# A change to a kernel

A Trainium2 kernel in raw Bass. Each change is traced through the code before it is run; then its result is given, and at the end why.

## The inputs

From the reference program:

~~~python
D_MODEL = 1024
BATCH = 1
SEQ = 128
DEPTH = 2
DEC_BATCH = 1
DEC_SEQ = 512
PAST_LEN = 128
GRID_W = 64
HEAD_DIM = 64
N_HEADS = D_MODEL // HEAD_DIM
H_RET = N_HEADS // 2
H_NA = N_HEADS - H_RET
RET_DK = HEAD_DIM
RET_DV = HEAD_DIM
RET_CHUNK = 128
WIN_R = 8
WIN_C = 16
NA_QB = 16
NA_KBW = NA_QB + WIN_C
NA_NCB = GRID_W // NA_QB
MLA_HEADS = N_HEADS
MLA_Q_LORA = 384
MLA_KV_LORA = 256
MLA_NOPE = 64
MLA_ROPE = 32
MLA_V = 64
MLA_SCALE = (MLA_NOPE + MLA_ROPE) ** -0.5
ROPE_BASE = 10000.0
D_FF = 4 * D_MODEL
Q_BLOCK = 128
N_A_LAYERS = (DEPTH + 1) // 2
N_C_LAYERS = DEPTH // 2
EPS = 1e-6
NEG_INF = -1e30
AC_IN = 2 * H_RET * RET_DK + 2 * H_RET * RET_DV + 3 * H_NA * HEAD_DIM
AC_OUT = H_RET * RET_DV + H_NA * HEAD_DIM
C_IN = MLA_Q_LORA + MLA_KV_LORA + MLA_ROPE
kernel_name = 'hybrid_retention_na_mla_flow_step'
~~~

The reference program's inputs, by name, type and shape:

~~~text
x_prompt: float32 [1, 128, 1024]
x_sample: float32 [1, 512, 1024]
state_ret_fwd: float32 [1, 1, 8, 64, 64]
state_ret_bwd: float32 [1, 1, 8, 64, 64]
cache_na_k: float32 [1, 1, 8, 128, 64]
cache_na_v: float32 [1, 1, 8, 128, 64]
cache_mla_ckv: float32 [1, 1, 128, 256]
cache_mla_kpe: float32 [1, 1, 128, 32]
c: float32 [1, 1024]
c_ctx: float32 [1024]
w_ada: float32 [2, 1024, 6144]
b_ada: float32 [2, 6144]
norm_gains: float32 [2, 4, 1024]
w_mlp_in: float32 [2, 1024, 4096]
w_mlp_out: float32 [2, 4096, 1024]
w_in_ac: float32 [1, 1024, 3584]
w_out_ac: float32 [1, 1024, 1024]
ret_decay_fwd: float32 [1, 8]
ret_decay_bwd: float32 [1, 8]
na_rpb: float32 [1, 8, 15, 31]
w_in_c: float32 [1, 1024, 672]
mla_q_norm: float32 [1, 384]
mla_kv_norm: float32 [1, 256]
w_uq: float32 [1, 384, 1536]
w_uk: float32 [1, 256, 1024]
w_uv: float32 [1, 256, 1024]
w_out_c: float32 [1, 1024, 1024]
~~~

## The kernel

This version passes the check below. Parts that the changes do not touch are left out, as marked.

~~~python
from contextlib import ExitStack
import concourse.bass as bass
from concourse import mybir
F32 = mybir.dt.float32
F32R = mybir.dt.float32r
ALU = mybir.AluOpType
ACT = mybir.ActivationFunctionType
AX = mybir.AxisListType
P = 128
D = 1024
KD = D // P
TL, TC = 512, 128
T = TL + TC
NP = 128
HALF = T // 2
ROWS, GRID_W = 8, 64
BLK = P // ROWS
NB = TL // P
HD = 64
NH = 8
NH_MLA = 16
KW = 32
NKEY = KW * ROWS
RPB_R, RPB_C = 15, 31
KQ, KKV = 3, 2
ROPE = 32
DFF = 4096
CH = 8
NCH = DFF // (CH * P)
EPS = 1e-6
MLA_SCALE = 96 ** -0.5
# ... lines 32 to 38 left out
NORMS = (("in0", 0), ("y0a", KD), ("in0m", KD), ("y0m", KD), ("in1", KD), ("cq", KQ), ("ckv", KKV),
# ... lines 40 to 54 left out
SECOND = {"out0": (2, 3, 4, 5, 6, 7, 0, 1), "down03": (2, 3, 4, 5, 6, 7, 0, 1), "in_c": (3, 4, 5, 1, 0, 2),
          "out1": (2, 3, 4, 5, 6, 7, 0, 1), "down13": (3, 4, 5, 6, 7, 2, 1, 0)}
# ... lines 57 to 59 left out
UQ_UNITS = tuple((kind, n) for n in range(4) for kind in "np") + tuple(("n", n) for n in range(4, 8))
def first_of(table):
    out, at = {}, 0
# ... lines 63 to 106 left out
    slots, before, after = [], [], []
    free, last = {}, -1
# ... lines 109 to 139 left out
NORM_AT = first_of(NORMS)
NORM_NO = {name: n for n, (name, _) in enumerate(NORMS)}
NORM_K = dict(NORMS)
DIRECT = {name: 2 if name[0] == "y" else 3 for name, _ in NORMS}
ADD_AT = {name: sum(max(0, k - DIRECT[m]) for m, k in NORMS[:n]) for n, (name, _) in enumerate(NORMS)}
# ... lines 145 to 152 left out
SLOT, BEFORE, SPLIT_AFTER = split_plan()
BY_HAND = tuple(range(PIECE_AT["out0"] + 2)) + (PIECE_AT["out1"], PIECE_AT["out1"] + 1) \
    + tuple(PIECE_AT["in_c"] + j for j in range(3, 7))
EVAC = evacuations()
# ... lines 157 to 173 left out
OPS = 2 * KD
IN_C = (3, 4, 5, 0, 1, 2)
GROUPS = tuple((0, j) for j in range(4, 12)) + tuple((1, j) for j in range(12))
# ... lines 177 to 179 left out
V_BANKS = (4, 3, 5, 6, 7)
# ... lines 181 to 186 left out
def ada_plan(layer):
    n, end = OPS * (G_AC if layer == 0 else G_MLP0), OPS * (G_MLP0 if layer == 0 else G_ALL)
# ... lines 189 to 191 left out
    for at, (name, u) in enumerate(units):
        count = min(rate.get(name, 4 + 2 * (name[0] == "d")), end - n)
# ... lines 194 to 202 left out
def build(nc, i, o):
    top = ExitStack()
    with top:
# ... lines 206 to 209 left out
        def lay(offset, *rows):
            with ExitStack() as s:
                if offset:
                    sb(f"pad{len(pads)}", [P, offset * 256], stack=s)
                    pads.append(offset)
                return [sb(name, shape, dt, s) for name, shape, dt in rows]
        pads = []
        ps = top.enter_context(nc.psum_tensor("ps", [P, 8, 512], F32))
# ... lines 218 to 223 left out
        def pair(g, rows=slice(0, P)):
            b = first_bank(g)
            return ps[rows, b:b + 2, 0:HALF]
        def single(g, rows=slice(0, P)):
            return ps[rows, first_bank(g), 0:HALF]
        def half(s):
            return slice(HALF * s, HALF * (s + 1))
        def two(ap):
            return ap.rearrange("p (n c) -> p n c", n=2)
        xT = sb("xT", [P, KD, T])
        ident = sb("ident", [P, P])
        ones = sb("ones", [P, P])
# ... lines 236 to 242 left out
        rstd = sb("rstd", [P, T])
        rs = sb("rs", [P, 2, 6])
        eps = sb("eps", [P, 1])
        sq = sb("sq", [P, 2, T])
        lgp, vmean, smean = sb("lgp", [P, 2, PAIRS]), sb("vmean", [P, 5, NH]), sb("smean", [P, NH])
        nt = sb("nt", [P, 2, T])
# ... lines 249 to 269 left out
        bias, mask, pA, pTA, kpast, vpast, nvs, smA, gnr = lay(
# ... lines 271 to 286 left out
        [plain_a] = lay(55, ("plain_a", [P, 2, T], F32))
        [plain_b] = lay(103, ("plain_b", [P, 2, T], F32))
        [kmas] = lay(134, ("kmas", [P, T + NP], F32))
        [cT] = lay(40, ("cT", [P, 6, T], F32))
        pastc, rt = lay(60, ("pastc", [P, 288], F32), ("rt", [P, 2, T], F32))
        [tokc] = lay(126, ("tokc", [P, 288], F32))
        cq_hi, cq_lo = lay(88, ("cq_hi", [P, KQ, T], F32R), ("cq_lo", [P, KQ, T], F32R))
        wx_hi, wx_lo = lay(110, ("wx_hi", [P, EXTRA, PIECE], F32R), ("wx_lo", [P, EXTRA, PIECE], F32R))
        w3_hi, w3_lo = lay(8, ("w3_hi", [P, 2, PIECE], F32R), ("w3_lo", [P, 2, PIECE], F32R))
        wm_hi, wm_lo = lay(0, ("wm_hi", [P, 5, PIECE], F32R), ("wm_lo", [P, 5, PIECE], F32R))
        pT, qB = lay(112, ("pT", [P, P_RING, TL], F32), ("qB", [P, 2, 2, TL], F32))
# ... lines 298 to 300 left out
        peak = [w_lo[:, side[e], T:T + 104] for e in range(2)]
        peak_past = [w_lo[:, side[e], T + 104:T + 112] for e in range(2)]
        peak_ctx, ident_r = w_lo[:, side[0], 752:864], w_lo[:, side[0], 896:1024]
        part_a = [nt[:, 1, 0:TL], rstd[:, 0:TL]]
# ... lines 305 to 312 stand in the diff
        csil_zero = sem("csil_zero")
        decay_in, dist_in = sem("decay_in"), sem("dist_in")
        w_in = [sem(f"w_in{n}") for n in range(STAGE)]
# ... lines 316 to 318 left out
        stored = sem("stored")
        w_hi_done, w_lo_done = sem("w_hi_done"), sem("w_lo_done")
        unit_done, act_evac, dve_evac = sem("unit_done"), sem("act_evac"), sem("dve_evac")
# ... lines 322 to 327 left out
        sq_done, added, sums_done, root_done, rs_ready, rstd_done = [
            [sem(f"{n}{s}") for s in range(2)]
            for n in ("sq_done", "added", "sums_done", "root_done", "rs_ready", "rstd_done")]
        x_done, h_full, h_hi_done, h_lo_done = [
            [sem(f"{n}{s}") for s in range(2)] for n in ("x_done", "h_full", "h_hi_done", "h_lo_done")]
# ... lines 333 to 357 left out
        y_t, y_out, gy_done, xN_first, xN_done = [sem(n) for n in ("y_t", "y_out", "gy_done", "xN_first", "xN_done")]
        class Chain:
            def __init__(self, engine, name):
                self.engine, self.sem, self.n, self.at = engine, sem(name), 0, 0
            def link(self, instruction):
                self.n += 1
                instruction.then_inc(self.sem, 1)
                self.engine.wait_ge(self.sem, self.at + self.n)
# ... lines 366 to 400 left out
        def spread(name, s):
            bank = {"ckv": 7 - s, "in0m": 7, "in1m": 7, "in1": 7 - 3 * s}.get(name, 4 + s)
            return ps[:, bank, 0:HALF]
# ... lines 404 to 433 left out
        def act_split(act, n):
            if n >= PIECE_AT["end"]:
                return
            width = piece_width(n)
            act.wait_ge(w_in[n % STAGE], 16 * loads_until(n))
            if BEFORE[n] is not None:
                used, count = piece_done(BEFORE[n])
                act.wait_ge(used, count)
            nc.scalar.activation(hi_place(n)[:, 0:width], stage[:, n % STAGE, 0:width], ACT.Copy)\
                .then_inc(w_hi_done, 1)
        def dve_split(dve, n):
            if n >= PIECE_AT["end"]:
                return
            width = piece_width(n)
            dve.wait_ge(w_hi_done, n + 1)
            nc.vector.tensor_tensor(lo_place(n)[:, 0:width], stage[:, n % STAGE, 0:width],
                                    hi_place(n)[:, 0:width].bitcast(F32), ALU.subtract).then_inc(w_lo_done, 1)
        def split_after(g):
            return [n for n in range(PIECE_AT["end"]) if SPLIT_AFTER[n] == g and n not in BY_HAND]
# ... lines 453 to 457 left out
            return (rt, rt_b)[g // 2][:, g % 2, :]
        def plain_place(g):
            return (plain_a, plain_b)[g // 2][:, g % 2, :]
# ... lines 461 to 472 stand in the diff
            return two(dback[:]) if h >= 3 else sq[:, :, 0:512]
# ... lines 474 to 479 stand in the diff
                n = PIECE_AT[name] + j
                src = piece_source(name, j)
                if n >= STAGE:
                    sp.wait_ge(w_lo_done, n - STAGE + 1)
                dst = stage[:, n % STAGE, 0:piece_width(n)].rearrange("p (k m) -> p k m", k=src.shape[1])
                sp.dma_start(dst, src).then_inc(w_in[n % STAGE], 16)
            def load_queries(j):
# ... lines 487 to 490 left out
                for e in range(2):
                    kind, at = UQ_UNITS[2 * j + e]
                    for k in range(KQ):
                        src = heads[:, k, 2 * at:2 * at + 2, 0:64] if kind == "n" else heads[:, k, 4 * at:4 * at + 4, 64:96]
                        to = dst[:, k, e, :].rearrange("p (h c) -> p h c", c=64 if kind == "n" else ROPE)
                        load = sp.dma_start(to, src)
                        load.then_inc(w_in[n % STAGE], 16)
            def turned_query(g):
                sp.wait_ge(q_turned, g + 1)
                for a in range(4):
                    rows = slice(ROPE * a, ROPE * (a + 1))
                    sp.dma_start(qm[64:96, 4 * g + a, :], turned_place(g)[rows]).then_inc(qrope_done, 16)
                    sp.dma_start(qm[96:P, 4 * g + a, :], plain_place(g)[rows]).then_inc(qrope_done, 16)
# ... lines 504 to 506 left out
            def load_slab(m):
# ... lines 508 to 511 left out
                src = i["w_ada"][layer].rearrange("(k p) m -> p k m", p=P)
                sp.dma_start(slab_place(m), src[:, k:k + SLAB_K, GRP * group:GRP * (group + 1)])\
                    .then_inc(slab_in[m % 2], 16)
            def load_mlp(layer):
                ops, _ = ADA[layer]
                for name, _ in mlp_stages(layer):
                    for j in range(dict(PIECES)[name]):
                        load_piece(name, j)
                        n, count = ops.get((name, j), (0, 0)) if j < 8 else (0, 0)
# ... lines 521 to 525 left out
            def table_rows():
                rpb = i["na_rpb"][0]
                at = rpb[:, ROWS - 1:ROWS, 0:1]
                src = bass.AP(at.tensor, at.offset, [[RPB_R * RPB_C, NH], [-RPB_C, ROWS], [1, ROWS * RPB_C]])
                sp.dma_start(rpb_rows[:], src).then_inc(rpb_in, 16)
            sp.dma_start(ident[:], i["c_ident"]).then_inc(const_in, 16)
# ... lines 532 to 578 left out
            sp.dma_start(o["new_na_v"][0, 0].rearrange("h t d -> t h d"),
                         nv[:, NB, :].rearrange("p (h d) -> p h d", h=NH)).then_inc(stored, 16)
# ... lines 581 to 583 left out
            sp.dma_start(o["new_na_k"][0, 0].rearrange("h t d -> t h d"), nkt[:]).then_inc(stored, 16)
            sp.wait_ge(ret_out, PAIRS)
            sp.dma_start(o["new_ret_fwd"][0, 0].rearrange("h k v -> k h v"), fin[0:64]).then_inc(stored, 16)
            sp.dma_start(o["new_ret_bwd"][0, 0].rearrange("h k v -> k h v"), fin[64:P]).then_inc(stored, 16)
# ... lines 588 to 591 left out
            sp.wait_ge(stored, 16 * 4)
# ... lines 593 to 617 left out
            sp.wait_ge(tok_out, 1)
            sp.dma_start(o["new_mla_ckv"][0, 0], tokc[:, 0:256]).then_inc(stored, 16)
            sp.dma_start(o["new_mla_kpe"][0, 0], tokc[:, 256:288]).then_inc(stored, 16)
# ... lines 621 to 633 stand in the diff
            def free_pair(g):
                if g == UNIT_AT["uq"] + 2:
                    return
                back = 3 if UNIT_AT["uq"] + 3 <= g < UNIT_AT["out1"] else 2
                if g >= back:
                    a, d = EVAC[g - back]
                    if a:
                        pe.wait_ge(act_evac, a)
                    if d:
                        pe.wait_ge(dve_evac, d)
# ... lines 644 to 699 left out
            def sum_squares(name, s):
                at, n, out = NORM_AT[name], NORM_K[name], sums_at(name, s)
                pe.wait_ge(sq_done[s], at + 1)
                if n > 3:
                    pe.wait_ge(added[s], ADD_AT[name] + n - DIRECT[name])
                mm(out, ones[:], rstd[:, half(s)], start=True, stop=False)
                for k in range(max(1, n - DIRECT[name] + 1), n):
                    pe.wait_ge(sq_done[s], at + k + 1)
                    last = mm(out, ones[:], sq[:, k % 2, half(s)], start=False, stop=k == n - 1)
                last.then_inc(sums_done[s], 1)
# ... lines 710 to 727 left out
            nc.tensor.transpose(ps[:, 4, 0:VROWS], vrow[:], ident[0:VROWS, 0:VROWS]).then_inc(rows_t, 1)
            nc.tensor.transpose(ps[:, 5, 0:96], brow[:], ident[0:96, 0:96]).then_inc(rows_t, 1)
# ... lines 730 to 744 left out
            def spread_rows(s):
                pe.wait_ge(rs_ready[s], 1)
                out = spread("in0", s)
                cols = (slice(0, 40), slice(40, 64))[s]
# ... lines 749 to 810 left out
            def ret_scores(m, kt):
                if m or kt > 1:
                    pe.wait_ge(sd_done, NB * m + kt - 1)
                for e in range(2):
                    rows = slice(64 * e, 64 * e + 64)
# ... lines 816 to 818 left out
            def ret_context(m):
                if m:
                    pe.wait_ge(ret_out, m)
                for e in range(2):
                    rows = slice(64 * e, 64 * e + 64)
# ... lines 824 to 832 left out
            def ret_end(m):
                pe.wait_ge(qe_done, m + 1)
                pe.wait_ge(state_done, 1)
                for s in range(2):
                    for e in range(2):
                        rows = slice(64 * e, 64 * e + 64)
# ... lines 839 to 887 left out
            def na_scores(t):
# ... lines 889 to 891 left out
                for e in range(2):
                    rows, out = slice(64 * e, 64 * e + 64), ps[:, 2 * (t % 2) + e, :]
# ... lines 894 to 898 left out
                if b < NB:
                    for e in range(2):
                        rows, out = slice(64 * e, 64 * e + 64), ps[:, 2 * (t % 2) + e, :]
# ... lines 902 to 913 left out
            def na_values(t):
# ... lines 915 to 920 left out
                if b < NB:
                    first, second = [(nv[:, 0], nv[:, 1]), (nvs[:, 0], nvs[:, 1]), (nvs[:, 1], nvs[:, 2]),
# ... lines 923 to 930 left out
                for n, (pair_m, block) in enumerate(gn_blocks(t)):
                    for e in range(2):
                        root = gnr[:, 5 * pair_m + block, e:e + 1].to_broadcast([P, HD])
# ... lines 934 to 960 left out
            def sums_beside(y_name, x_name, s, last_sums, at):
                return {0: {3: lambda: sum_squares(y_name, s)},
                        last_sums: {6: lambda: sum_squares(x_name, s)}}.get(at)
            def project_out(layer):
# ... lines 965 to 967 left out
                x_hi, x_lo = (o_hi, o_lo) if layer else (h2_hi, h2_lo)
                if layer:
                    unit_pair(name, 0, KD, P, x_hi, x_lo, ready)
# ... lines 971 to 976 stand in the diff
                for name, c in mlp_stages(layer):
                    s = unit_tile(name, 0)[1] if c == 0 else None
                    for u in range(16 if c == NCH - 1 and name[0] == "d" else 8):
                        at = u + 8 * (name[0] == "d")
# ... lines 981 to 983 left out
                        else:
                            def ready(k, j):
                                pe.wait_ge(h2_lo_done, base + k + 1)
                            after = sums_beside(y_name, x_name, 1, 7, at) if s == 0 else None
# ... lines 988 to 995 stand in the diff
                        base += CH
            def ada_beside(layer, name, u):
                _, steps = ADA[layer]
# ... lines 999 to 1005 left out
            def past_keys():
                pe.wait_ge(mla_in, 16 * 3)
                for k in range(KKV):
                    nc.tensor.transpose(ps[:, 6, P * k:P * (k + 1)], pastc[:, P * k:P * (k + 1)], ident[:])
                nc.tensor.transpose(ps[0:ROPE, 7, 0:P], pastc[:, 256:288], ident[:]).then_inc(pc_t, 1)
            def query_sums():
                pe.wait_ge(pc_out, 1)
                sum_squares("cq", 0)
# ... lines 1014 to 1083 left out
            for j in range(12):
# ... lines 1085 to 1087 left out
                if j == 2:
                    pe.wait_ge(act_evac, EVAC[UNIT_AT["uk"] + 7][0])
# ... lines 1090 to 1130 left out
            def context_values(g):
# ... lines 1132 to 1134 left out
                for left in (True, False):
                    for pp in range(2):
                        cols = slice(P * (2 * (g % 2) + pp), P * (2 * (g % 2) + pp + 1))
                        for e in range(2):
                            h = 4 * g + 2 * pp + e
                            v = vm[:, 5, HD * h:HD * (h + 1)] if left else ones[:, 0:HD]
                            bank = 5 - g // 2 if left else 6 + g // 2
# ... lines 1142 to 1207 left out
                        values(p, i // 2 - 2)
                        values(p, i // 2 - 1)
            values(MLA_PAIRS - 1, 4)
# ... lines 1211 to 1227 stand in the diff
            f = nc.scalar.activation
            def square(name, s, k, src):
                no = NORM_NO[name]
                if k == 0 and no > 1:
                    act.wait_ge(sums_done[s], no - 1)
                if k >= 3:
                    act.wait_ge(added[s], ADD_AT[name] + k - 2)
                dst = sq[:, k % 2, half(s)] if k else rstd[:, half(s)]
                f(dst, src, ACT.Square).then_inc(sq_done[s], 1)
            def square_root(name, s, features):
                no = NORM_NO[name]
                act.wait_ge(sums_done[s], no)
                f(spread(name, s), sums_at(name, s), ACT.Sqrt, scale=1.0 / features, bias=eps[:])\
                    .then_inc(root_done[s], 1)
            def operand(name, s, k):
                layer, which, shift = MODULATED[name]
                place, out = norm_place(name, s, k), hA_hi if name == "in0" else hM_hi
# ... lines 1245 to 1249 left out
                if name not in AFFINE_NO:
                    for a, b, g in HALVES[1]:
                        last = f(out[:, k, a:b], place[:, a - HALF:b - HALF], ACT.Identity,
                                 bias=mod[:, layer, 8 * shift + k, g:g + 1])
                    last.then_inc(h_hi_done[1], 1)
                    return
                for a, b, g in HALVES[1]:
                    part = place[:, a - HALF:b - HALF]
                    last = f(part, part, ACT.Identity, scale=coef[:, layer, which, k, g:g + 1],
                             bias=mod[:, layer, 8 * shift + k, g:g + 1])
                last.then_inc(affine_done, 1)
                act.wait_ge(affine_done, KD * AFFINE_NO[name] + k + 1)
                f(out[:, k, half(1)], place, ACT.Copy).then_inc(h_hi_done[1], 1)
            def y_square(name, stage, u):
                j, s = unit_tile(stage, u)
                act.wait_ge(dve_evac, EVAC[UNIT_AT[stage] + u][1])
                square(name, s, u % 8, yT[:, j, half(s)])
            def x_square(name, s, r, k):
                act.wait_ge(x_done[s], KD * r + k + 1)
# ... lines 1269 to 1284 left out
            f(cexp[:], vecT[:, ROW_C:ROW_C + 16], ACT.Exp, scale=-1.0).then_inc(c_exp, 1)
# ... lines 1286 to 1288 left out
            def token_roots(s):
                cols = (slice(0, NB), slice(NB, NB + 1))[s]
                f(rs[:, 0, cols], rs[:, 1, cols], ACT.Sqrt, scale=1.0 / D, bias=eps[:]).then_inc(root_done[s], 1)
# ... lines 1292 to 1311 left out
            def row_copy(p, bank):
                act.wait_ge(ada_red, p + 1)
                f(ada_rows[p], ps[:, bank, :], ACT.Copy).then_inc(row_out, 1)
            for j in range(20):
# ... lines 1316 to 1318 left out
                dst, scale = ((oT, 1.0), (kT, HD ** -0.5), (gate, 1.0), (oT[:, 4:KD], HD ** -0.5), (kn, 1.0))[j // 4]
# ... lines 1320 to 1323 left out
                if j in GATE_AT:
                    m = GATE_AT.index(j)
                    act.wait_ge(act_evac, EVAC[8 + m][0])
# ... lines 1327 to 1411 left out
            def gn_root_step():
                act.wait_ge(gn_var, PAIRS)
                f(gnr[:, 0:5 * PAIRS, :].rearrange("p n h -> p (n h)"), ps[:, 6, 448:448 + 10 * PAIRS], ACT.Sqrt, bias=eps[:]).then_inc(gn_root, 1)
# ... lines 1415 to 1449 left out
            def up(name, u, v):
                g, (j, s) = UNIT_AT[name] + u, unit_tile(name, u)
                cols = slice(0, T) if s is None else half(s)
# ... lines 1453 to 1457 left out
                else:
                    f(r32[:, v % 2, cols], single(g), ACT.Relu).then_inc(act_evac, 1)
                act.wait_ge(act_evac, EVAC[g][0])
                if s == 0:
                    f(s2[:, v % 2, cols], r32[:, v % 2, cols], ACT.Square)
                f(h2_hi[:, j, cols], r32[:, v % 2, cols], ACT.Square).then_inc(h2_hi_done, 1)
            def project_out(layer):
                name, y_name, x_name = f"out{layer}", f"y{layer}a", f"in{layer}m"
                for u in range(16):
# ... lines 1467 to 1472 left out
                    f(yT[:, j, half(s)], single(g), ACT.Copy).then_inc(act_evac, 1)
# ... lines 1474 to 1476 left out
                if ("copy", name, u) in steps:
                    row_copy(steps["copy", name, u], 6)
            def gated_tile(j):
# ... lines 1480 to 1485 stand in the diff
                    early = c == 0 and unit_tile(name, 0)[1] == 0
                    for u in range(16 if c == NCH - 1 and name[0] == "d" else 8):
                        at = u + 8 * (name[0] == "d")
                        final = c == NCH - 1 and name[0] == "d"
# ... lines 1490 to 1494 left out
                        elif final and u == 8:
                            square_root("y1m", 0, D)
# ... lines 1497 to 1503 left out
                            v += 1
                        elif c == 0:
                            g, (j, s) = UNIT_AT[name] + u, unit_tile(name, u)
# ... lines 1507 to 1512 stand in the diff
                        if early:
                            squares_beside(x_name, 1, 2 * layer, at, RES16)
                            operands_beside(x_name, 1, at, MOD16)
# ... lines 1516 to 1526 left out
            def latents(u):
# ... lines 1528 to 1531 left out
                f(cT[0:m, j, half(s)], single(g, slice(0, m)), ACT.Copy).then_inc(act_evac, 1)
                if j < KQ:
                    act.wait_ge(act_evac, EVAC[g][0])
                    square("cq", s, (u - 3) % 3, cT[:, j, half(s)])
                elif u >= 9 and j != 5:
                    act.wait_ge(act_evac, EVAC[g][0])
                    square("ckv", 1, u - 9, cT[:, j, half(1)])
            def query_high(s):
                for k in range(KQ):
                    act.wait_ge(cn_full, KQ * s + k + 1)
                    f(cq_hi[:, k, half(s)], nt[:, k % 2, half(s)], ACT.Copy).then_inc(cn_hi, 1)
# ... lines 1543 to 1581 left out
            act.wait_ge(act_evac, EVAC[UNIT_AT["in_c"] + 11][0])
            f(kmas[64:96, TL + NP:T + NP], cT[0:ROPE, 5, TL:T], ACT.Copy).then_inc(km_rope, 1)
            for u, (kind, n) in enumerate(UQ_UNITS):
# ... lines 1585 to 1591 left out
                else:
                    for e in range(2):
                        last = f(two(qm[0:64, 2 * n + e, :]), pair(g, slice(64 * e, 64 * e + 64)), ACT.Copy,
                                 scale=MLA_SCALE)
# ... lines 1596 to 1606 left out
            for m in range(8):
# ... lines 1608 to 1610 left out
                for s in range(2):
                    src = ps[64 * s:64 * s + 64, first_bank(g):first_bank(g) + 2, 0:384]
# ... lines 1613 to 1662 left out
            f(ident_r, ident[:], ACT.Copy).then_inc(pe_rows, 1)
# ... lines 1664 to 1674 left out
            act.wait_ge(stored, 16 * 6)
# ... lines 1676 to 1694 left out
                        for n in range(2):
                            act_split(act, PIECE_AT["out1"] + n)
            pair_high(MLA_PAIRS - 2)
# ... lines 1698 to 1708 stand in the diff
            link = chain.link
            tt, ts, stt = nc.vector.tensor_tensor, nc.vector.tensor_scalar, nc.vector.scalar_tensor_tensor
            def root(name, s):
                no = NORM_NO[name]
                dve.wait_ge(root_done[s], no + 1)
                nc.vector.reciprocal(spread(name, s), spread(name, s)).then_inc(rstd_done[s], 1)
            def residual(name, layer, which, r, s, k):
                first, cols = KD * r, half(s)
                dve.wait_ge(rstd_done[s], NORM_NO[name] + 1)
                if k >= 4:
                    dve.wait_ge(x_done[s], first + k - 3)
                place = norm_place(name, s, k)
                for a, b, g in HALVES[s]:
                    part = slice(a - HALF * s, b - HALF * s)
                    last = stt(place[:, part], yT[:, k, a:b], coef[:, layer, which, k, g:g + 1],
                               spread(name, s)[:, part], ALU.mult, ALU.mult)
                link(last)
                tt(xT[:, k, cols], xT[:, k, cols], place, ALU.add).then_inc(x_done[s], 1)
            def modulate(name, s, k):
                layer, which, _ = MODULATED[name]
                dve.wait_ge(rstd_done[s], NORM_NO[name] + 1)
                if k >= 4:
                    dve.wait_ge(h_lo_done[s], KD * MOD_NO[name] + k - 3)
                place, x = norm_place(name, s, k), xT[:, k, half(s)]
# ... lines 1733 to 1739 left out
                else:
                    last = tt(place, x, spread(name, 1), ALU.mult)
                last.then_inc(h_full[s], 1)
            def low(name, s, k):
                layer, _, shift = MODULATED[name]
                dve.wait_ge(h_hi_done[s], KD * MOD_NO[name] + k + 1)
                place, (hi, lo) = norm_place(name, s, k), (hA_hi, hA_lo) if name == "in0" else (hM_hi, hM_lo)
                hi, lo = hi[:, k, half(s)].bitcast(F32), lo[:, k, half(s)]
                if s == 0:
                    last = stt(lo, place, mod[:, layer, 8 * shift + k, 0:1], hi, ALU.add, ALU.subtract)
                elif name not in AFFINE_NO:
                    for a, b, g in HALVES[1]:
                        part = slice(a - HALF, b - HALF)
                        last = stt(lo[:, part], place[:, part], mod[:, layer, 8 * shift + k, g:g + 1], hi[:, part],
                                   ALU.add, ALU.subtract)
                else:
                    last = tt(lo, place, hi, ALU.subtract)
                last.then_inc(h_lo_done[s], 1)
            def last_tile(k):
# ... lines 1759 to 1766 stand in the diff
                    for g in range(2):
                        gain = vecT[:, ROW_GAIN + 32 * layer + 8 * which:ROW_GAIN + 32 * layer + 8 * which + 8]
                        m = mod[:, layer, 8 * part:8 * part + 8, g]
                        last = stt(coef[:, layer, which, :, g], m, 1.0 if which in (A1, A2) else 0.0, gain,
                                   ALU.add, ALU.mult)
                    link(last)
            def first_columns():
                dve.wait_ge(mod_t, 1)
                cols = ps[:, 1, :].rearrange("p (n j c) -> p j n c", n=4, j=4)
                for g in range(2):
                    last = tt(mod[:, 0, 0:16, g].rearrange("p (j n) -> p j n", j=4), cols[:, :, :, g],
                              badaT[:, 0, 0:16].rearrange("p (j n) -> p j n", j=4), ALU.add)
# ... lines 1779 to 1781 left out
            def mod_pair(p, bank):
                layer, first = GROUPS[2 * p]
                dve.wait_ge(row_t, p + 1)
                cols = ps[:, bank, :].rearrange("p (j c) -> p j c", j=4)
# ... lines 1786 to 1822 left out
            def turned_out(j):
                b, g = j // 2, j % 2
                dve.wait_ge(x_t, j + 1)
                src, tiles = ps[:, 4 + (j if j < 8 else j + 2) % 4, :], slice(4 * g, 4 * g + 4)
# ... lines 1827 to 1832 left out
            def token_roots(s):
                cols = (slice(0, NB), slice(NB, NB + 1))[s]
                dve.wait_ge(root_done[s], 1)
                nc.vector.reciprocal(rs[:, 0, cols], rs[:, 0, cols]).then_inc(rs_ready[s], 1)
# ... lines 1837 to 1879 left out
            def decay_end():
# ... lines 1881 to 1891 left out
                for e in range(2):
                    rows = slice(64 * e, 64 * e + 64)
# ... lines 1894 to 1920 left out
            def centred(dst, src, mean):
                src, dst = [x.rearrange("p (h d) -> p h d", d=HD) for x in (src, dst)]
# ... lines 1923 to 1958 left out
            for b in range(5):
                src = ps[:, V_BANKS[b], :]
# ... lines 1961 to 2249 left out
            def late_sums(p, e, which):
                n = CTX + 10 * p + 6 + e
                if which == 0:
# ... lines 2253 to 2255 left out
                    tt(part_b[e], pT[:, n % P_RING, :], pT[:, (n + 2) % P_RING, :], ALU.add).then_inc(sum_b, 1)
# ... lines 2257 to 2259 left out
                tt(part_b[e], part_b[e], part_a[e], ALU.add).then_inc(sum_b, 1)
            def inverse(bank, c):
                cols = slice(P * c, P * (c + 1))
# ... lines 2263 to 2305 left out
                    late_sums(MLA_PAIRS - 1, e, which)
            dve.wait_ge(m_sum, MLA_PAIRS)
            for c in range(4):
                inverse(6, c)
# ... lines 2310 to 2323 stand in the diff
            nc.gpsimd.memset(cwide[:], 0.0).then_inc(csil_zero, 1)
            nc.gpsimd.memset(ones[:], 1.0).then_inc(filled, 1)
            nc.gpsimd.memset(eps[:], EPS).then_inc(filled, 1)
            nc.gpsimd.memset(gnb[:], 0.0).then_inc(filled, 1)
            pool.wait_ge(filled, 3)
            nc.gpsimd.memset(gnb[0:64, 0:64], 1.0 / HD).then_inc(filled, 1)
            nc.gpsimd.memset(gnb[64:P, 64:P], 1.0 / HD).then_inc(filled, 1)
            def add_square(name, s, k):
                if not 1 <= k <= NORM_K[name] - DIRECT[name]:
                    return
                pool.wait_ge(sq_done[s], NORM_AT[name] + k + 1)
                if k > 1:
                    pool.wait_ge(added[s], ADD_AT[name] + k - 1)
                sub(rstd[:, half(s)], rstd[:, half(s)], sq[:, k % 2, half(s)], ALU.add).then_inc(added[s], 1)
            def decay_product(h):
# ... lines 2339 to 2342 left out
                sub(diagonal, diagonal, ident[:, None, :].to_broadcast([P, 2, P]), ALU.add).then_inc(d_used, 1)
            decay_product(3)
            pool.wait_ge(v_done, 8)
            nc.gpsimd.memset(bias[:], 0.0).then_inc(bias_zero, 1)
# ... lines 2347 to 2360 left out
            for n in range(3 * PAIRS):
# ... lines 2362 to 2364 left out
                for e in range(2):
                    u = (16, 8, 0)[i3]
                    sub(bm[:, n % 2, e, 0:NKEY].rearrange("p (c r) -> p c r", r=ROWS),
                        bias_window(2 * m + e, u),
                        mask[:, (0, 1, 3)[i3], :].rearrange("p (c r) -> p c r", r=ROWS), ALU.add).then_inc(bm_done, 1)
# ... lines 2370 to 2388 left out
            pool.wait_ge(added[1], ADD_AT["in1"])
# ... lines 2390 to 2410 left out
            def early_sums(p, e, which):
                n = CTX + 10 * p + e
                pool.wait_ge(m_e, n + 3 + 2 * which)
                if which == 0:
                    if p:
                        pool.wait_ge(sum_b, 4 * (p - 1) + 2 * e + 2)
                    sub(part_a[e], pT[:, n % P_RING, :], pT[:, (n + 2) % P_RING, :], ALU.add).then_inc(sum_a, 1)
                else:
                    pool.wait_ge(sum_a, 4 * p + e + 1)
                    sub(part_a[e], part_a[e], pT[:, (n + 4) % P_RING, :], ALU.add).then_inc(sum_a, 1)
# ... lines 2421 to 2450 left out
def shape_constants():
# ... lines 2452 to 2464 left out
    for b in range(NB):
        first = int(np.clip(b * BLK - 8, 0, GRID_W - KW))
# ... lines 2467 to 2501 left out
~~~

## The check

Each version is built for the chip and then run in the instruction-level simulator with its race detector on. The run must end, and the outputs must be finite and agree with the reference within bounds. A version can fail by a data race, a semaphore race, a deadlock, NaN or inf, wrong values, a read of memory that it has not written, or a refusal by the build. The simulator fills memory that was never written with NaN and refuses most reads of bytes that still belong to an earlier tile.

## Change 1, to the kernel above

~~~diff
--- before.py
+++ after.py
@@ -305,8 +305,8 @@
         part_b = [sq[:, 0, 0:TL], sq[:, 1, 0:TL]]
         inv = nt[:, 0, 0:TL]
         [o8] = lay(40, ("o8", [P, KD, 2 * (T + NP)], F32R))
-        xN, gy = lay(20, ("xN", [P, KD, T], F32), ("gy", [P, KD, HALF], F32))
-        [ytok] = lay(0, ("ytok", [P, 5, D], F32))
+        ytok, xtok1, gtok, gy = lay(0, ("ytok", [P, 3, D], F32), ("xtok1", [P, 3, D], F32), ("gtok", [P, 3, D], F32),
+                                    ("gy", [P, KD, HALF], F32))
         const_in, rows_in, x_in = sem("const_in"), sem("rows_in"), sem("x_in")
         prompt_in = sem("prompt_in")
         ada_in = [sem(f"ada_in{k}") for k in range(KD)]
@@ -461,12 +461,26 @@
         o_tiles = [o8[:, k] for k in range(KD)]
         o_hi = [x[:, 0:T] for x in o_tiles]
         o_lo = [x[:, T:2 * T] for x in o_tiles]
-        def result_parts(k, s, y):
-            first, w = 40 * s, 24 if s else 40
-            grid = xN[:, k, 0:TL].rearrange("p (r c) -> p c r", r=ROWS)[:, first:first + w, :]
-            parts = [(grid, y[:, 0:ROWS * w].rearrange("p (c r) -> p c r", r=ROWS),
-                      xT[:, k, HALF * s:HALF * s + ROWS * w].rearrange("p (c r) -> p c r", r=ROWS))]
-            return parts + [(xN[:, k, TL:T], y[:, ROWS * w:HALF], xT[:, k, TL:T])] if s else parts
+        def token_rows(s, b):
+            return (slice(0, P) if b == 2 else slice(4 * b, 4 * b + 4)) if s else slice(3 * b, min(3 * b + 3, ROWS))
+        def token_count(s, b):
+            return P if s and b == 2 else (token_rows(s, b).stop - token_rows(s, b).start) * (24 if s else 40)
+        def token_block(tile, s, b):
+            if s and b == 2:
+                return tile[:, TL - HALF:HALF]
+            width = TL - HALF if s else HALF
+            return tile[:, 0:width].rearrange("p (c r) -> p r c", r=ROWS)[:, token_rows(s, b), :]
+        late = [("x", k) for k in range(KD)]
+        for v in range(KD):
+            if 3 <= v < 7:
+                late += [("first", 2 * v - 6), ("first", 2 * v - 5)]
+            if v:
+                late.append(("g", v - 1))
+        late.append(("g", KD - 1))
+        late_bank = {(kind, k): (1 if kind == "first" else 6) + (2 if kind == "first" else 1) * (k % 2) for kind, k in late}
+        def late_before(kind, k):
+            n = late.index((kind, k))
+            return [m + 1 for m in range(n) if late_bank[late[m]] == late_bank[kind, k]][-1:]
         spare = stage[:, 2:4, :].rearrange("p n c -> p (n c)")
         gn_square = [spare[:, T * m:T * (m + 1)] for m in range(PAIRS - 1)] + [rstd[:]]
         def back_place(h):
@@ -474,6 +488,11 @@
         def gn_blocks(t):
             return [divmod(n, 5) for n in range(3 * (t - 2), 3 * (t - 1)) if 0 <= n < 5 * PAIRS]
         block = top.enter_context(nc.Block())
+        def store_rows(queue, s, b):
+            rows, place, width = token_rows(s, b), (ytok, gtok)[s], 24 if s else 40
+            grid = o["y_sample"][0].rearrange("(r c) d -> r c d", r=ROWS)[:, 40 * s:40 * s + width, :]
+            for n, r in enumerate(range(rows.start, rows.stop)):
+                queue.dma_start(grid[r], place[width * n:width * (n + 1), b, :]).then_inc(stored, 16)
         @block.sync
         def _(sp):
             def load_piece(name, j):
@@ -621,13 +640,14 @@
             load_pieces("uv")
             load_pieces("out1")
             load_mlp(1)
-            for a, b in ((0, 4), (4, 7), (7, 8)):
-                sp.wait_ge(y_out, b)
-                cols = slice(P * a, P * b)
-                sp.dma_start(o["y_sample"][0, :, cols].rearrange("(b p) d -> p b d", p=P), ytok[:, 0:NB, cols])\
-                    .then_inc(stored, 16)
-                sp.dma_start(o["y_prompt"][0, :, cols], ytok[:, NB, cols]).then_inc(stored, 16)
-            sp.wait_ge(stored, 16 * 12)
+            sp.wait_ge(y_out, late.index(("first", KD - 1)) + 1)
+            for b in range(3):
+                store_rows(sp, 0, b)
+            sp.wait_ge(xN_done, 2)
+            store_rows(sp, 1, 0)
+            sp.wait_ge(xN_done, 6)
+            sp.dma_start(o["y_prompt"][0], gtok[:, 2, :]).then_inc(stored, 16)
+            sp.wait_ge(stored, 16 * (6 + 2 * ROWS + 1))
         @block.tensor
         def _(pe):
             mm = nc.tensor.matmul
@@ -971,6 +991,46 @@
                 for u in range(2 * layer, 16):
                     unit(name, u, KD, P, x_hi, x_lo, ready=ready if u == 0 else None,
                          beside=sums_beside(f"y{layer}a", f"in{layer}m", 0, 4, u - 8))
+            def late_turn(kind, k):
+                n = late.index((kind, k))
+                for count in late_before(kind, k):
+                    pe.wait_ge(y_out, count)
+                if kind == "x":
+                    pe.wait_ge(x_done[1], 3 * KD)
+                    tile, s = xT[:, k, HALF:T], 1
+                elif kind == "first":
+                    pe.wait_ge(xN_first, k + 1)
+                    tile, s = xT[:, k, 0:HALF], 0
+                else:
+                    pe.wait_ge(gy_done, k + 1)
+                    tile, s = gy[:, SECOND["down13"][k], :], 1
+                for b in range(3):
+                    last = nc.tensor.transpose(ps[0:token_count(s, b), late_bank[kind, k], P * b:P * (b + 1)],
+                                               token_block(tile, s, b), ident[:])
+                last.then_inc(y_t, 1)
+            def late_beside(u):
+                if u < 8:
+                    return {4: lambda: late_turn("x", u)}
+                v, after = u - 8, {}
+                if v == 0:
+                    after[3] = lambda: sum_squares("y1m", 0)
+                if 3 <= v < 7:
+                    after[2] = lambda: late_turn("first", 2 * v - 6)
+                    after[4] = lambda: late_turn("first", 2 * v - 5)
+                if v:
+                    after[6] = lambda: late_turn("g", v - 1)
+                return after
+            def token_sums():
+                at, n = NORM_AT["y1m"], NORM_K["y1m"]
+                parts = [(rstd[:, half(1)], False), (sq[:, (n - 1) % 2, half(1)], True)]
+                pe.wait_ge(sums_done[0], NORM_NO["y1m"] + 1)
+                pe.wait_ge(added[1], ADD_AT["y1m"] + n - DIRECT["y1m"])
+                pe.wait_ge(sq_done[1], at + n)
+                for b in (2, 0, 1):
+                    for k, (tile, end) in enumerate(parts):
+                        last = mm(ps[0:token_count(1, b), 5, b:b + 1], token_block(tile, 1, b), ones[:, 0:1],
+                                  start=k == 0, stop=end)
+                last.then_inc(sums_done[1], 1)
             def mlp(layer):
                 y_name, x_name = f"y{layer}a", f"in{layer}m"
                 base = 40 * layer
@@ -988,8 +1048,8 @@
                             if c == NCH - 1 and layer == 0:
                                 after = {8: sums_beside("y0m", "in1", 0, 4, 0),
                                          13: {0: lambda: sum_squares("in1", 0)}}.get(u)
-                            elif c == NCH - 1 and u == 8:
-                                after = {3: lambda: sum_squares("y1m", 0)}
+                            elif c == NCH - 1:
+                                after = late_beside(u)
                             unit(name, u, CH, P, h2_hi, h2_lo, ready=ready if u == 0 else None, beside=after)
                         ada_beside(layer, name, u)
                     if name[0] == "d":
@@ -1211,17 +1271,8 @@
             weight_sums(MLA_PAIRS - 1)
             project_out(1)
             mlp(1)
-            sum_squares("y1m", 1)
-            pe.wait_ge(dve_evac, EVAC[-1][1])
-            for k in range(KD):
-                pe.wait_ge(xN_first, k + 1)
-                pe.wait_ge(xN_done, k + 1)
-                if k >= 2:
-                    pe.wait_ge(y_out, k - 1)
-                for b in range(5):
-                    last = nc.tensor.transpose(ps[:, 2 * (k % 2) + b // 4, P * (b % 4):P * (b % 4 + 1)],
-                                               xN[:, k, P * b:P * (b + 1)], ident[:])
-                last.then_inc(y_t, 1)
+            token_sums()
+            late_turn("g", KD - 1)
         @block.scalar
         def _(act):
             chain = Chain(act, "act_chain")
@@ -1480,6 +1531,25 @@
                 for a, b, g in HALVES[1]:
                     last = f(gy[:, j, a - HALF:b - HALF], yT[:, j, a:b], ACT.Copy, scale=coef[:, 1, G2, j, g:g + 1])
                 last.then_inc(gy_done, 1)
+            def late_copy(kind, k):
+                n, bank = late.index((kind, k)), late_bank[kind, k]
+                act.wait_ge(y_t, n + 1)
+                s, place, j = {"x": (1, xtok1, k), "first": (0, ytok, k), "g": (1, gtok, SECOND["down13"][k])}[kind]
+                rows = token_count(s, 0)
+                src = ps[0:rows, bank, 0:2 * P].rearrange("p (b f) -> p b f", b=2)
+                f(place[0:rows, 0:2, P * j:P * (j + 1)], src, ACT.Copy)
+                rows = token_count(s, 2)
+                f(place[0:rows, 2, P * j:P * (j + 1)], ps[0:rows, bank, 2 * P:3 * P], ACT.Copy).then_inc(y_out, 1)
+            def late_copies(u):
+                if u < 8:
+                    late_copy("x", u)
+                    return
+                v = u - 8
+                if 3 <= v < 7:
+                    late_copy("first", 2 * v - 6)
+                    late_copy("first", 2 * v - 5)
+                if v:
+                    late_copy("g", v - 1)
             def mlp(layer):
                 y_name, x_name, v = f"y{layer}a", f"in{layer}m", 40 * layer
                 for name, c in mlp_stages(layer):
@@ -1507,6 +1577,8 @@
                             act.wait_ge(unit_done, g + 1)
                             f(yT[:, j, half(s)], single(g), ACT.Copy).then_inc(act_evac, 1)
                         elif final:
+                            if layer:
+                                late_copies(u)
                             y_square(f"y{layer}m", name, u)
                             if layer and u >= 8:
                                 gated_tile(unit_tile(name, u)[0])
@@ -1698,11 +1770,11 @@
             pair_high(MLA_PAIRS - 1)
             project_out(1)
             mlp(1)
-            square_root("y1m", 1, D)
-            for k in range(KD):
-                act.wait_ge(y_t, k + 1)
-                src = ps[:, 2 * (k % 2):2 * (k % 2) + 2, :].rearrange("p n c -> p (n c)")[:, 0:T]
-                f(ytok[:, :, P * k:P * (k + 1)], src.rearrange("p (b f) -> p b f", b=5), ACT.Copy).then_inc(y_out, 1)
+            act.wait_ge(sums_done[1], NORM_NO["y1m"] + 1)
+            f(rs[:, 0, 2:3], ps[:, 5, 2:3], ACT.Sqrt, scale=1.0 / D, bias=eps[:]).then_inc(root_done[1], 1)
+            f(rs[0:96, 0, 0:2], ps[0:96, 5, 0:2], ACT.Sqrt, scale=1.0 / D, bias=eps[0:96]).then_inc(root_done[1], 1)
+            act.wait_ge(xN_done, 4)
+            store_rows(nc.scalar, 1, 1)
         @block.vector
         def _(dve):
             chain = Chain(dve, "dve_chain")
@@ -1759,8 +1831,7 @@
                 dve.wait_ge(rstd_done[0], NORM_NO["y1m"] + 1)
                 link(stt(nt[:, k % 2, half(0)], yT[:, k, half(0)], coef[:, 1, G2, k, 0:1], spread("y1m", 0),
                          ALU.mult, ALU.mult))
-                for out, y, x in result_parts(k, 0, nt[:, k % 2, half(0)]):
-                    tt(out, y, x, ALU.add).then_inc(xN_first, 1)
+                tt(xT[:, k, half(0)], xT[:, k, half(0)], nt[:, k % 2, half(0)], ALU.add).then_inc(xN_first, 1)
             def coefficients(layer, part):
                 which = {SCALE1: A1, GATE1: G1, SCALE2: A2, GATE2: G2}.get(part)
                 if which is not None:
@@ -2310,14 +2381,19 @@
             pair_scaled(MLA_PAIRS - 1)
             project_out(1)
             mlp(1)
-            root("y1m", 1)
-            dve.wait_ge(rstd_done[1], NORM_NO["y1m"] + 1)
-            dve.wait_ge(gy_done, KD)
-            for k in range(KD):
-                link(tt(gy[:, k, :], gy[:, k, :], spread("y1m", 1), ALU.mult))
-                for out, y, x in result_parts(k, 1, gy[:, k, :]):
-                    last = tt(out, y, x, ALU.add)
-                last.then_inc(xN_done, 1)
+            no = NORM_NO["y1m"]
+            dve.wait_ge(root_done[1], no + 2)
+            nc.vector.reciprocal(rs[:, 0, 2:3], rs[:, 0, 2:3])
+            link(nc.vector.reciprocal(rs[0:96, 0, 0:2], rs[0:96, 0, 0:2]))
+            dve.wait_ge(y_out, len(late) - 1)
+            for b in range(3):
+                rows = slice(0, token_count(1, b))
+                stt(gtok[rows, b, P:D], gtok[rows, b, P:D], rs[rows, 0, b:b + 1], xtok1[rows, b, P:D], ALU.mult, ALU.add)\
+                    .then_inc(xN_done, 1)
+                if b == 0:
+                    dve.wait_ge(y_t, len(late))
+                stt(gtok[rows, b, 0:P], ps[rows, late_bank["g", KD - 1], P * b:P * (b + 1)], rs[rows, 0, b:b + 1],
+                    xtok1[rows, b, 0:P], ALU.mult, ALU.add).then_inc(xN_done, 1)
         @block.gpsimd
         def _(pool):
             sub = nc.gpsimd.tensor_tensor
~~~

### Trace

1. The hunks in order.
- Layout: `xN` and `ytok` [P,5,D] go. `ytok`, `xtok1`, `gtok` [P,3,D] and `gy` are laid from offset 0.
- Helpers: `result_parts` goes. `token_rows`, `token_count`, `token_block`, `late`, `late_bank`, `late_before` and `store_rows` arrive.
- Sync: row stores gated by `y_out` and `xN_done`, with a new `stored` total.
- - PE: `late_turn`, `late_beside` and `token_sums` on banks 1, 3, 5, 6, 7. The old tail goes.
- Act: `late_copy`, `late_copies`, two roots into `rs`, one store set.
- DVE: `last_tile` adds in place into `xT`. The tail works by tokens.

2. Layout in bytes. Each [P,3,D] F32 tile is 12288 B, three are 36864 B, and `gy` is 8·320·4 = 10240 B, ending at 47104 B. If an offset unit is 256 F32 elements (1 KiB), as `sb(f"pad{len(pads)}", [P, offset * 256]` suggests, the range is 0 to 46 KiB. Before, `xN` took 20 to 40 KiB, `gy` 40 to 50, `ytok` 0 to 20. So the range shrinks and adds no space. What changes is when bytes are written: `ytok` was written only after all units, while `xtok1` is now written from u = 0 of the last down stage.

3. Which other tiles share 0 to 46 KiB at that time? `w3_hi` is at 8, `wm_hi` at 0, `cT` at 40, `o8` at 40. `o8` feeds out1 only. `wm` has five pieces and `w3` two; which pieces `hi_place` gives them is left out. `w3` and `wm` are of PIECE width, and PIECE is not printed. If mlp1 pieces, `down13` included, live in `wm` at 0, then `xtok1` at 12 KiB would overwrite live weights. The old `xN` at 20 to 40 KiB was written by `last_tile` during v = 1 to 3 of the same stage, and `gy` at 40 to 50 from u = 8. The new early range is 12 to 24 KiB from u = 0 and 0 to 12 from v = 3. `lay(8, w3_hi...)` and `lay(0, wm_hi...)` cannot both still serve mlp1 when `xN` is written at 20 unless pieces stop before 20 KiB. The deciding lines of `hi_place` and `SLOT` are left out.

4. Token geometry. For s = 0, b = 0, 1, 2 the rows are 3, 3, 2 of 40 columns: 120, 120, 80. For s = 1, b = 0, 1 give 4·24 = 96 each and b = 2 gives 128. HALF is 320, and s = 1 has 192 sample columns, then `TL - HALF:HALF` = 192:320. `"p (c r) -> p r c"` with rows r gives a stationary operand of shape [128, 3, 40] with element steps 1 and 8. Out partitions 120 for 120 tokens. The operand has two free dims, which dim 0 partition stepping allows. The output [120, 128] is in F32 at partition 0.

5. Bank map. `late_bank`: first gives 1 + 2(k%2) = 1 or 3, others 6 + k%2. Are 1, 3, 6, 7 free of the units' single banks? `first_bank` is left out. The old tail used banks 0 to 3 after the last unit. `spread("y1m", s)` is bank 4 + s, and `root` for s = 0 reads bank 4 throughout. `sums_at` is left out. Bank 6 carried `ada_beside` copies (`row_copy(..., 6)`) in earlier stages. In `single`, the remaining set must be a ring; banks 1 and 3 are used only from v = 3, which suggests that something occupies them until `y1m` sums at v = 0 finish. The layout cannot be settled from what is printed.

6. `late` order. `late` starts x0..x7. Then v = 0 adds none; v = 1: g0; v = 2: g1; v = 3: first0, first1, g2; v = 4: first2, first3, g3; v = 5: first4, 5, g4; v = 6: first6, 7, g5; v = 7: g6; then g7. Total 8 + 8 + 8 = 24. PE order in `late_beside`: at v, position 2 first, 4 first, 6 g. The same order. Act order in `late_copies`: first, first, g. The same.

7. Counts of `y_out`: one increment per `late_copy`, 23 from the act (x 8, first 8, g0..g6 7). g7 is never copied. Sync waits `late.index(("first", 7)) + 1`. Indices: g0 8, g1 9, first0 10, first1 11, g2 12, first2 13, 14, g3 15, 16, 17, g4 18, 19, 20, g5 21, g6 22, g7 23. first7 is index 20, so the wait is 21. DVE waits `len(late) - 1` = 23. Both are reachable.

8. Bank reuse waits. `late_before("x", 2)` gives x0's count 1. g0 in bank 6: the previous bank 6 entry is x6, count 7. g7 in bank 7: the previous is g5, index 21, count 22. All earlier in order. first2 in bank 1 waits first0, count 11. No cycle inside the list.

9. Does the PE block on the act? At u, PE position 4 does `late_turn("x", u)`, waiting for `y_out` of x(u-2), which the act does in `late_copies(u-2)`. The act at u waits `y_t` ≥ u + 1 before `y_square(u)`. PE unit u runs the turn within itself, so the act's wait is met before unit u ends. For PE unit u from u = 2 on, `free_pair` needs evacuations of g - 2, which the DVE does: `y_square` waits `dve_evac`. So no circle there.

10. At v: PE `late_turn("g", v-1)` waits `gy_done` ≥ v. `gated_tile(unit_tile(name, u)[0])` runs on act after `y_square` in v - 1, so v increments are made after step v - 1. At v = 3 PE waits `xN_first` ≥ 1 for first0. The DVE does `last_tile(k)` at unprinted points; formerly `xN_first` was used only at the tail. `last_tile` waits `rstd_done[0]`, whose root comes from act `elif final and u == 8: square_root("y1m", 0, D)`; the order of that branch relative to other work is partly left out, yet its `sums_done[0]` comes from PE v = 0, position 3. If `last_tile` runs two per step from v = 2 or so, first0 and first1 at v = 3 fit; the DVE calls are left out.

11. gy versus `SECOND`. `gated_tile(j)` runs in the order of `SECOND["down13"]` = (3,4,5,6,7,2,1,0), and `late_turn("g", k)` reads `gy[:, SECOND["down13"][k], :]` after `gy_done` ≥ k + 1. Do the unit indices u = 8 + k map to `SECOND[k]`? The g copy writes feature j = SECOND[k]; the last, k = 7, is j = 0, so DVE writes `0:P` from PSUM and `P:D` from gtok. Consistent.

12. `x` turn: `xT[:, k, HALF:T]` after `x_done[1]` ≥ 3·KD. Residuals numbered r = 0..2 on half 1 (layer 0 attention and MLP, layer 1 attention) make 24. The final residual for y1m is not in x_done. Good. `first` reads `xT[:, k, 0:HALF]`, rewritten in place by `last_tile` with `link` after nt and then `xN_first`. Is anyone still reading half 0 of `xT`? modulate for in1m s = 0 is earlier on the DVE itself, ahead of the `y1m` root whose `rstd_done[0]` `last_tile` waits for, and squares of in1m s = 0 come before its root. Closed.

13. `last_tile` nt ring: `nt[:, k % 2, half(0)]` is reused at k + 2 after the add on the same queue. The DVE's `xN_first` sum is not linked before the k + 2 write, but the add at k reads earlier in order and an intervening linked op stands between. `link` at k + 1 waits the chain semaphore on an op issued after the reader, and in strict FIFO that wait covers the reader; the form is that of the old code with `xN` as output.

14. `token_sums`: waits `sums_done[0]` ≥ no + 1, `added[1]`, `sq_done[1]` ≥ at + n. n is 8, DIRECT 2, so `added` covers k = 1..6 and the leftover is k = 7 in slot 1, `(n-1) % 2` = 1. rstd half 1 holds k = 0..6. Correct: `sum_squares` for n = 8 uses `range(max(1, 7), 8)`. The output is in bank 5, columns 0, 1, 2, F32 matmul with moving `ones[:, 0:1]`, b order 2, 0, 1. Each start=True clears bank bits for its quadrants, but each b's group opens and closes before the next, so nothing is lost. Increment on the last; matmuls complete in order.

15. What was in bank 5? If a unit's single lay there, the evacuation must precede. The last unit's evacuation by DVE is implied: `sq_done[1]` ≥ at + 8 follows `y_square(15)`, which waits `dve_evac` of unit 15. That covers the removed `pe.wait_ge(dve_evac, EVAC[-1][1])`.

16. Act tail: `sums_done[1]` ≥ NORM_NO + 1, Sqrt to `rs[:, 0, 2:3]` from `ps[:, 5, 2:3]`, then 96 rows; two increments on `root_done[1]`. Its earlier count: token_roots once for in0, then one per norm: no, so no + 2 is the total. DVE waits no + 2. Two ops on one queue in order. Does any other engine access bank 5? DVE is waiting. Good.

17. DVE tail: reciprocals of `rs`, the first unlinked, the second linked. The first writes column 2 and is read at b = 2 with two blocks between; the link waits the second op's chain value. VectorE is strict FIFO, with waits and three stts before the read. `rs[rows, 0, b:b+1]` is used as a pointer scalar with `xtok1` and `gtok`, all from partition 0. A detector that counts only semaphore order might ask; on one engine completions are in order, and the wait on the later one covers the earlier.

18. Then `gtok` is written by the act: `y_out` increments only on the second `f` of each `late_copy`, ordered after the first on the ACT FIFO. DVE at 23 sees all. `gtok` in place with stt: same-start overlap, element by element. The PSUM stt has a single PSUM tensor input. DVE reads bank 7 after `y_t` ≥ 24. Does the act still read bank 7 then? g5's copy precedes g7's turn through count 22, and DVE has waited 23. For b = 0 the first stt needs no `y_t`.

19. Stores: `xN_done` increments two per b. Sync waits 2 for b = 0, 6 for the prompt; act waits 4 for b = 1. Completion of both stts is covered since the increments are in queue order. `stored` is incremented by sync and act queues: s = 0 has 8 rows, s = 1 8 rows, the prompt one: 17. The final wait is 16·(6 + 16 + 1) = 16·23. Before, 16·12 with 6 late stores: earlier 6. Agreed. All stores are counted to the full total, so no partial count is trusted.

20. Store shapes: `place[width * n:width * (n + 1), b, :]`, for s = 0 b = 0 n = 0..2 rows 0:40, 40:80, 80:120; grid[r] is [40, D]. Transposed token order is r outer, c inner: matches. For s = 1, b = 1: rows 4..7, n = 0..3, 24 wide. Columns are 40:64. `xT` columns c·8 + r hold (c, r), as in the old `result_parts`. Correct.

21. Late copies for s = 0: `src` is 120 rows for two blocks, then 80. s = 1: 96, 96, 128. All written bytes only. Act reads 384 columns within a bank of 512.

22. Weighing. The values, counts and order agree wherever printed. The open risks are banks 1, 3, 6, 7 beside the units' ring, whose `first_bank` is unseen, and weights at 0 to 24 KiB. The riskiest new access is the act's early write of `xtok1` at u = 0; it is ordered after `x_done[1]` and the turn, but the line that frees those bytes is unseen. No printed fault stands, so the forecast is a pass, with a data race as the chief alternative.

Verdict before the run: it passes the check (chance of passing: 66 in 100).

### Result

The version was refused by the build.

~~~text
AssertionError: matmul: the stationary operand (lhsT) lowers to [[5120, 128], [1, 4], [8, 24]], which must be a [K, M] pattern with exactly one free dimension (got 3 dims including the partition dim); slice or rearrange lhsT so its free dims merge (the compiler back end: "RHS AP can only have one free dimension")
  line 1053, in mlp: unit(name, u, CH, P, h2_hi, h2_lo, ready=ready if u == 0 else None, beside=after)
  line 674, in unit: beside[j]()
  line 1013, in <lambda>: return {4: lambda: late_turn("x", u)}
  line 1008, in late_turn: last = nc.tensor.transpose(ps[0:token_count(s, b), late_bank[kind, k], P * b:P * (b + 1)],
~~~

## Trying a fix

The build refuses the first `late_turn("x", u)`. Its stationary operand is `token_block(xT[:, k, HALF:T], 1, 0)`: `"p (c r) -> p r c"` sliced to 4 rows gives [1, 4] and [8, 24], while lhsT may have one free dimension. Step 4 saw two free dims and allowed them by the partition rule alone. The new `token_block` sets it off, for "first", "g" and both operands in `token_sums` too. Single rows would have one free dimension, but they would put outputs at partition 24 or 40, off the 32-partition tile positions. This repair takes contiguous tokens: 15, 15, 10 grid columns, or 12 and 12, of 8 tokens keep the counts 120, 120, 80 and 96, 96. `store_rows` must then send each grid column's eight partitions to eight DRAM rows, and with one store per grid column `stored` counts 64 such stores.

~~~diff
--- before.py
+++ after.py
@@ -462,13 +462,13 @@
         o_hi = [x[:, 0:T] for x in o_tiles]
         o_lo = [x[:, T:2 * T] for x in o_tiles]
-        def token_rows(s, b):
-            return (slice(0, P) if b == 2 else slice(4 * b, 4 * b + 4)) if s else slice(3 * b, min(3 * b + 3, ROWS))
+        def token_columns(s, b):
+            return slice(12 * b, 12 * b + 12) if s else slice(15 * b, min(15 * b + 15, 40))
         def token_count(s, b):
-            return P if s and b == 2 else (token_rows(s, b).stop - token_rows(s, b).start) * (24 if s else 40)
+            return P if s and b == 2 else (token_columns(s, b).stop - token_columns(s, b).start) * ROWS
         def token_block(tile, s, b):
             if s and b == 2:
                 return tile[:, TL - HALF:HALF]
-            width = TL - HALF if s else HALF
-            return tile[:, 0:width].rearrange("p (c r) -> p r c", r=ROWS)[:, token_rows(s, b), :]
+            columns = token_columns(s, b)
+            return tile[:, ROWS * columns.start:ROWS * columns.stop]
         late = [("x", k) for k in range(KD)]
         for v in range(KD):
@@ -490,8 +490,8 @@
         block = top.enter_context(nc.Block())
         def store_rows(queue, s, b):
-            rows, place, width = token_rows(s, b), (ytok, gtok)[s], 24 if s else 40
-            grid = o["y_sample"][0].rearrange("(r c) d -> r c d", r=ROWS)[:, 40 * s:40 * s + width, :]
-            for n, r in enumerate(range(rows.start, rows.stop)):
-                queue.dma_start(grid[r], place[width * n:width * (n + 1), b, :]).then_inc(stored, 16)
+            columns, place = token_columns(s, b), (ytok, gtok)[s]
+            grid = o["y_sample"][0].rearrange("(r c) d -> c r d", r=ROWS)
+            for n, c in enumerate(range(columns.start, columns.stop)):
+                queue.dma_start(grid[40 * s + c], place[ROWS * n:ROWS * (n + 1), b, :]).then_inc(stored, 16)
         @block.sync
         def _(sp):
@@ -648,5 +648,5 @@
             sp.wait_ge(xN_done, 6)
             sp.dma_start(o["y_prompt"][0], gtok[:, 2, :]).then_inc(stored, 16)
-            sp.wait_ge(stored, 16 * (6 + 2 * ROWS + 1))
+            sp.wait_ge(stored, 16 * (6 + GRID_W + 1))
         @block.tensor
         def _(pe):
~~~

Every token block becomes one contiguous free run, so the refusal should go for transposes and token sums alike. Block sizes stay, so copies, roots and the vector tail need no edit. Half 0 stores 40 columns and half 1 stores 24, which matches the new `stored` total of 71 increments of 16. The main risk is what the refusal hid: banks 1, 3, 6 and 7 beside the units, and the early bytes of `xtok1`, both resting on lines left out. Chance of passing: 77 in 100.

The patched version deadlocked.

~~~text
DeadlockException: Deadlock detected!
simulate(): machine quiescent with 9 timeline(s) still parked — deadlock:
  Core 0: PE is stuck at I-12275 (EventSemaphore, just before kernel.py:1031): sums_done0 (Sem153) is 9 and must be >= 10. Everything found on this core that adds to it has run; PE I-12002 (Matmult, kernel.py:728) is the last in program order.
  Core 0: ACT is stuck at I-15165 (Activation, kernel.py:1774): sums_done1 (Sem154) is 8 and must be >= 10. PE I-12281 (Matmult, kernel.py:1031) would add 1, but comes 6 instructions after I-12275, where PE is stuck. What has yet to be added would bring it only to 9.
[cut]
~~~

### A second try, on top of the first

The run shows the first fault gone: the build accepts the blocks, and a deadlock that the refusal hid now shows. PE in `token_sums` wants `sums_done[0]` at 10 and it is 9; ACT wants `sums_done[1]` at 10, which the remaining product would bring only to 9. `NORM_NO` counts from zero at "in0", whose roots go through `token_roots`; `square_root` waits for plain `no`, and `square` for `no - 1`. So each half has nine sums after "y1m", whose number is 9. The change added one in both new waits. This repair uses plain `NORM_NO["y1m"]` in both, as an extra increment would only hide the wrong count. `root_done[1]` does include "in0", so its nine earlier roots and two new ones give `no + 2`, which stays.

~~~diff
--- before.py
+++ after.py
@@ -1024,5 +1024,5 @@
                 at, n = NORM_AT["y1m"], NORM_K["y1m"]
                 parts = [(rstd[:, half(1)], False), (sq[:, (n - 1) % 2, half(1)], True)]
-                pe.wait_ge(sums_done[0], NORM_NO["y1m"] + 1)
+                pe.wait_ge(sums_done[0], NORM_NO["y1m"])
                 pe.wait_ge(added[1], ADD_AT["y1m"] + n - DIRECT["y1m"])
                 pe.wait_ge(sq_done[1], at + n)
@@ -1771,5 +1771,5 @@
             project_out(1)
             mlp(1)
-            act.wait_ge(sums_done[1], NORM_NO["y1m"] + 1)
+            act.wait_ge(sums_done[1], NORM_NO["y1m"])
             f(rs[:, 0, 2:3], ps[:, 5, 2:3], ACT.Sqrt, scale=1.0 / D, bias=eps[:]).then_inc(root_done[1], 1)
             f(rs[0:96, 0, 0:2], ps[0:96, 5, 0:2], ACT.Sqrt, scale=1.0 / D, bias=eps[0:96]).then_inc(root_done[1], 1)
~~~

PE finds its 9 already there, and its last product raises the other half from 8 to 9, which frees ACT for the two roots and so DVE for the tail. The run reached `token_sums`, so all earlier turns on PE were issued without blocking. What remains untested is the tail itself: the token order of the stores, the 71 store increments and the unlinked first reciprocal, whose race would be a fault of its own. Chance of passing: 82 in 100.

The patched version passed the check.

The passing run confirms the contiguous blocks, the eight-row stores and the lowered thresholds together; the patched version was not run on a chip. The patch cures both faults and adds no wait. It gives up the 16 row stores of the samples for 64 column stores. The wait on `sums_done[0]`, which PE itself raises earlier in its queue, could likely be dropped instead of lowered.

## Why change 1 failed

The first rule comes from the build's message: a stationary operand may have exactly one free dimension. Before the change, `result_parts` reordered the tokens on the DVE, so PE transposed plain slices, `xN[:, k, P * b:P * (b + 1)]`.

The second fault's rule is that a wait must ask for no more than its increments can bring. The removed tail used `square_root("y1m", 1, D)`, whose wait is for plain `no`.

On a chip. The build refuses this version, so no program exists and nothing reaches a chip.

The trace in hindsight. Step 4 went wrong. It built the right kind of pattern, "element steps 1 and 8", then closed with "two free dims, which dim 0 partition stepping allows". That rule concerns where partitions come from; it says nothing of how many free dimensions a stationary operand may have. Asking whether the outer step equals the inner count times the inner step would have shown that the two do not merge.

Steps 14 and 16 passed the new waits on `sums_done` without a count. `square_root` waits only for `no`, and `square` waits for `no - 1` before the next norm, so the printed code already showed the second fault, which the first try's run then bore out. Step 16 counted only `root_done`, and that count holds: it needed no change. Step 22 then summed up with "The values, counts and order agree wherever printed", which is false for these two thresholds.

Step 17 counts three stts before the read at b = 2, where the printed loop issues four; this changes nothing in the outcome.

To carry over. When a change feeds a rearranged or strided view to a transpose or as `lhsT`, write out its step and count pairs and check that the free dimensions merge into one. When a change writes a new semaphore threshold, count the increments that can arrive before the wait must pass, and compare the result with the neighbouring waits on that same semaphore.
